# A change to a kernel

A Trainium2 kernel in Tile for eight cores. Each change is traced through the code before it is run; then its result is given, and at the end why.

## The inputs

From the reference program:

~~~python
D_MODEL = 1024
BATCH = 1
SEQ = 4096
DEPTH = 1
N_META = 16
RET_HEADS = 4
RET_WIDTH = D_MODEL // 2
RET_DV = RET_WIDTH // RET_HEADS
RET_DK = RET_DV // 2
RET_QK_WIDTH = RET_HEADS * RET_DK
CHUNK = 128
ROPE_BASE = 10000.0
POOL_WINDOWS = (2, 4, 8, 16)
POOL_GROUPS = len(POOL_WINDOWS)
POOL_WIDTH = D_MODEL // 2
POOL_CH = POOL_WIDTH // POOL_GROUPS
MIX_WIDTH = RET_WIDTH + POOL_WIDTH
IN_COLS = 2 * RET_QK_WIDTH + 2 * RET_WIDTH + POOL_WIDTH
N_GROUPS = 4
EXPERTS_PER_GROUP = 8
N_EXPERTS = N_GROUPS * EXPERTS_PER_GROUP
D_EXPERT = D_MODEL // 2
TOP_K = 2
MOE_BLOCK = 128
LN_EPS = 1e-5
GN_EPS = 1e-6
ALPHA = (2 * DEPTH) ** 0.25
BETA = (8 * DEPTH) ** -0.25
kernel_name = 'hybrid_retention_pool_hmoe'
_drawn_inputs = setup_float32
def setup_float32(seed: int = 0) -> dict:
    key = jax.random.key(0)
    ks = jax.random.split(key, 22)
    def nrm(k, shape, scale):
        return jax.random.normal(k, shape, jnp.float32) * scale
    return {
        'x': nrm(ks[0], (BATCH, SEQ, D_MODEL), 1.0),
        'meta_tokens': nrm(ks[1], (N_META, D_MODEL), 1.0),
        'ln_emb_g': 1.0 + nrm(ks[2], (D_MODEL,), 0.02),
        'ln_emb_b': nrm(ks[3], (D_MODEL,), 0.02),
        'w_in': nrm(ks[4], (DEPTH, D_MODEL, IN_COLS), D_MODEL ** -0.5),
        'pool_w': nrm(ks[5], (DEPTH, POOL_GROUPS, POOL_CH, POOL_CH), POOL_CH ** -0.5),
        'pool_b': nrm(ks[6], (DEPTH, POOL_GROUPS, POOL_CH), 0.01),
        'pool_scale': 1.0 + nrm(ks[7], (DEPTH, POOL_WIDTH), 0.02),
        'w_out': nrm(ks[8], (DEPTH, MIX_WIDTH, D_MODEL), BETA * MIX_WIDTH ** -0.5),
        'ln1_g': 1.0 + nrm(ks[9], (DEPTH, D_MODEL), 0.02),
        'ln1_b': nrm(ks[10], (DEPTH, D_MODEL), 0.02),
        'router_group_w': nrm(ks[11], (DEPTH, D_MODEL, N_GROUPS), D_MODEL ** -0.5),
        'router_group_b': nrm(ks[12], (DEPTH, N_GROUPS), 0.01),
        'router_expert_w': nrm(ks[13], (DEPTH, D_MODEL, N_EXPERTS), D_MODEL ** -0.5),
        'router_expert_b': nrm(ks[14], (DEPTH, N_EXPERTS), 0.01),
        'expert_w_gate': nrm(ks[15], (DEPTH, N_EXPERTS, D_MODEL, D_EXPERT), D_MODEL ** -0.5),
        'expert_w_up': nrm(ks[16], (DEPTH, N_EXPERTS, D_MODEL, D_EXPERT), D_MODEL ** -0.5),
        'expert_w_down': nrm(ks[17], (DEPTH, N_EXPERTS, D_EXPERT, D_MODEL), BETA * D_EXPERT ** -0.5),
        'ln2_g': 1.0 + nrm(ks[18], (DEPTH, D_MODEL), 0.02),
        'ln2_b': nrm(ks[19], (DEPTH, D_MODEL), 0.02),
    }
def setup_float32(seed=0):
    import zlib
    import numpy as np
    out = dict(_drawn_inputs(seed))
    spreads = {}
    factors = {'meta_tokens': 14.487,
     'pool_b': 7.91,
     'pool_scale': 5.467,
     'router_group_b': 19.037,
     'router_expert_b': 19.616,
     'ln2_g': 8.426,
     'ln2_b': 8.266,
     'ln_emb_b': 3.491}
    for name, (base, spread) in spreads.items():
        noise = np.random.default_rng([zlib.crc32(name.encode()), seed]).standard_normal(out[name].shape)
        drawn = base * np.exp(spread * noise) if base else spread * noise
        out[name] = __import__('jax').numpy.asarray(drawn.astype(out[name].dtype))
    for name, factor in factors.items():
        out[name] = (out[name] * factor).astype(out[name].dtype)
    return out
def setup_inputs():
    return {k: jnp.asarray(v).astype(jnp.bfloat16) for k, v in setup_float32(0).items()}
~~~

## The kernel

This version passes the check below. Parts that the changes do not touch are left out, as marked.

~~~python
import contextlib
import numpy as np
import ml_dtypes
import concourse.bass as bass
import concourse.tile as tile
from concourse import mybir
F32 = mybir.dt.float32
BF = mybir.dt.bfloat16
ALU = mybir.AluOpType
AF = mybir.ActivationFunctionType
AX = mybir.AxisListType
G8 = [list(range(8))]
P = 128
D = 1024
T = 4
NE = 32
ALPHA = 2.0 ** 0.25
# ... lines 18 to 20 left out
def _consts():
    c = {}
    h = np.arange(4)
    gam = 1.0 - 2.0 ** (-5.0 - h)
    inv = 10000.0 ** (-np.arange(32, dtype=np.float64) / 32)
    pos = np.arange(4112, dtype=np.float64)
    ang = (pos[:, None] * inv[None, :].astype(np.float32).astype(np.float64))
    cos, sin = np.cos(ang), np.sin(ang)
    cosf = np.concatenate([cos, cos], 1)
    sinf = np.concatenate([-sin, sin], 1)
    i = (pos - 16) % 128
    dq = gam[None, :] ** i[:, None]
    dk = gam[None, :] ** (-i[:, None]) * 0.125
    dec = np.concatenate([dq, dk], 1)
    full = np.stack([cosf[:, None, :] * dec[:, :, None], sinf[:, None, :] * dec[:, :, None]], 1)
    full = full.reshape(4112, 2, 512)
    c["rope"] = full[16:].reshape(4096, 1024).astype(NPBF)
    ext = np.zeros((32, 2, 256))
    ext[:16] = full[:16, :, 256:]
    c["rope_ext"] = ext.reshape(32, 512).astype(NPBF)
    wst = np.zeros((8, 128, 9, 2))
    for core in range(8):
        for half in range(2):
            for pair in range(2):
                g = gam[2 * pair + half]
                for cp in range(core):
                    wst[core, half * 64:half * 64 + 64, cp, pair] = g ** (512.0 * (core - 1 - cp))
                wst[core, half * 64:half * 64 + 64, 8, pair] = g ** (512.0 * core + 128.0)
    g128 = np.zeros((8, 128, 2))
    for half in range(2):
        for pair in range(2):
            g128[:, half * 64:half * 64 + 64, pair] = gam[2 * pair + half] ** 128.0
    em = np.zeros((8, 128, 2))
# ... lines 54 to 60 stand in the diff
            for back in range(w):
                j = ii - back
                v = 1.0 / w - (1.0 if back == 0 else 0.0)
                if j >= 0:
                    band[j, g, 0, ii] = v
                else:
                    band[128 + j, g, 1, ii] = v
                    band[32 + j, g, 2, ii] = v
    c["band"] = band.reshape(128, 4 * 3 * 128).astype(NPBF)
    m = np.zeros((128, 3, 128))
    jj, i2 = np.meshgrid(np.arange(128), np.arange(128), indexing="ij")
    m[:, 0] = (i2 >= jj)
    m[:, 1] = np.eye(128)
    m[:, 2] = (jj < i2)
    c["m128"] = m.reshape(128, 384).astype(NPBF)
    return c
class Ctx:
    pass
def load_consts(k):
    nc, cp = k.nc, k.cpool
    cs = _consts()
    k.dram = {n: nc.inline_tensor(v, name="c_" + n) for n, v in cs.items()}
    pid = k.pid
    k.mhalf = cp.tile([P, 4], F32, name="mhalf")
    nc.vector.memset(k.mhalf[:], -0.5)
    k.m128 = cp.tile([P, 3, 128], BF, name="m128")
    nc.sync.dma_start(out=k.m128[:], in_=k.dram["m128"][:, :].rearrange("p (a b) -> p a b", a=3))
    k.causal, k.ident, k.tri = k.m128[:, 0], k.m128[:, 1], k.m128[:, 2]
# ... lines 89 to 124 stand in the diff
        k.bc[n] = t_
    k.pool_w = k.apool.tile([P, 4, 128], BF, name="pool_w")
    nc.scalar.dma_start(out=k.pool_w[:], in_=k.ins["pool_w"][0].rearrange("g c d -> c g d"))
    k.w_out = k.apool.tile([P, 8, D], BF, name="w_out")
    nc.scalar.dma_start(out=k.w_out[:], in_=k.ins["w_out"][0].rearrange("(k p) c -> p k c", p=128))
    k.rw = cp.tile([P, 8, 36], BF, name="rw")
    nc.scalar.dma_start(out=k.rw[:, :, 0:4], in_=k.ins["router_group_w"][0].rearrange("(k p) c -> p k c", p=128))
    nc.scalar.dma_start(out=k.rw[:, :, 4:36], in_=k.ins["router_expert_w"][0].rearrange("(k p) c -> p k c", p=128))
# ... lines 133 to 138 stand in the diff
    for j in range(width // 512):
        nc.vector.bn_stats(out=st[:n, j], in_=src[j] if isinstance(src, list) else src[:, j * 512:(j + 1) * 512])
    mv = k.small.tile([P, 2], F32, name="mv")
    nc.vector.bn_aggr(out=mv[:n], in_=st[:n].rearrange("p a b -> p (a b)"))
    rs = k.small.tile([P, 2], F32, name="rs")
    nc.gpsimd.tensor_scalar(rs[:n, 0:1], mv[:n, 1:2], eps, None, ALU.add)
    nc.gpsimd.tensor_tensor(rs[:n, 0:1], rs[:n, 0:1], k.mhalf[:n, 0:1], ALU.pow)
    nc.vector.scalar_tensor_tensor(rs[:n, 1:2], mv[:n, 0:1], -1.0, rs[:n, 0:1], ALU.mult, ALU.mult)
    return mv, rs
def embed_tile(k, src, n, hT, off, res):
    nc = k.nc
    mv, rs = ln_stats(k, src, n, 1e-5)
    xn = k.work.tile([P, D], BF, name="xn")
    nc.vector.tensor_scalar(xn[:n], src, mv[:n, 0:1], rs[:n, 0:1], ALU.subtract, ALU.mult)
    pt = k.ptr.tile([P, 8, 128], BF, name="tr")
    for j in range(8):
        nc.tensor.transpose(pt[:, j, :n], xn[:n, j * 128:(j + 1) * 128], k.ident[:n, :n])
    for j in range(8):
        if j % 2:
            nc.vector.tensor_scalar(hT[:, j, off:off + n], pt[:, j, :n], k.cols[:, j:j + 1], k.cols[:, 8 + j:9 + j], ALU.mult, ALU.add)
        else:
            nc.scalar.activation(hT[:, j, off:off + n], pt[:, j, :n], AF.Identity, bias=k.cols[:, 8 + j:9 + j], scale=k.cols[:, j:j + 1])
    if res is not None:
        nc.gpsimd.tensor_tensor(res, xn[:n], k.bc["ln_emb_g"][:n], ALU.mult)
        nc.gpsimd.tensor_tensor(res, res, k.bc["ln_emb_b"][:n], ALU.add)
def proj(k, hT, off, n, a, b):
    nc = k.nc
    ps = k.pmm.tile([P, 512], F32, name="mm")
    for j in range(8):
        nc.tensor.matmul(ps[:n, :b - a], lhsT=hT[:, j, off:off + n], rhs=k.w_in[:, j, a:b], start=(j == 0), stop=(j == 7))
    return ps
def rope(k, ps, n, nh, tab, out):
    nc = k.nc
    w = nh * 64
    a = k.work.tile([P, 512], BF, name="ra")
    b = k.work.tile([P, 512], BF, name="rb_")
    nc.vector.tensor_tensor(a[:n, :w], ps[:n, :w], tab[:, 0, :], ALU.mult)
    pv = ps[:n, :w].rearrange("p (h s d) -> p h s d", s=2, d=32)
    bv = b[:n, :w].rearrange("p (h s d) -> p h s d", s=2, d=32)
    tv = tab[:, 1, :].rearrange("p (h s d) -> p h s d", s=2, d=32)
    for s in range(2):
        nc.vector.tensor_tensor(bv[:, :, s, :], pv[:, :, 1 - s, :], tv[:, :, s, :], ALU.mult)
    nc.gpsimd.tensor_tensor(out, a[:n, :w], b[:n, :w], ALU.add)
def phase_a(k):
    nc = k.nc
    cp = k.cpool
    pt = k.ptr.tile([P, 8, 128], BF, name="tr")
    nc.tensor.transpose(pt[:, 0, :24], k.rows[:, :], k.ident[:24, :24])
    k.cols = k.apool.tile([P, 32], F32, name="cols")
    nc.vector.tensor_copy(k.cols[:, 0:24], pt[:, 0, :24])
    nc.vector.tensor_tensor(k.cols[:, 24:28], k.cols[:, 16:20], k.cols[:, 20:24], ALU.mult)
# ... lines 190 to 204 stand in the diff
    ke = k.apool.tile([32, 256], BF, name="ke")
    rope(k, proj(k, hTe, 0, 32, 256, 512), 32, 4, k.rope_ext, ke[:])
    ve = k.apool.tile([32, 512], BF, name="ve")
    nc.scalar.copy(ve[:], proj(k, hTe, 0, 32, 512, 1024)[:32])
    kvm = k.pmm.tile([P, 512], F32, name="mm")
    for h in range(4):
        o = 64 * (h % 2)
        nc.tensor.matmul(kvm[o:o + 64, (h // 2) * 128:(h // 2) * 128 + 128], lhsT=ke[:16, h * 64:h * 64 + 64], rhs=ve[:16, h * 128:h * 128 + 128], start=True, stop=True)
    kvms = k.apool.tile([P, 2, 128], F32, name="kvms")
    nc.vector.tensor_copy(kvms[:], kvm[:, 0:256].rearrange("p (a b) -> p a b", a=2))
    kvs = []
    for t in range(T):
        qk_t = k.apool.tile([P, 512], BF, name=f"qk{t}")
        rope(k, proj(k, hT, t * 128, P, 0, 512), P, 8, k.rope[:, t], qk_t[:])
        qk.append(qk_t)
        v_t = k.apool.tile([P, 512], BF, name=f"v{t}")
        nc.scalar.copy(v_t[:], proj(k, hT, t * 128, P, 512, 1024)[:])
        v.append(v_t)
        kv = k.pmm.tile([P, 512], F32, name="mm")
        for h in range(4):
            o = 64 * (h % 2)
            nc.tensor.matmul(kv[o:o + 64, (h // 2) * 128:(h // 2) * 128 + 128], lhsT=qk_t[:, 256 + h * 64:320 + h * 64], rhs=v_t[:, h * 128:h * 128 + 128], start=True, stop=True)
        kv_s = k.apool.tile([P, 2, 128], F32, name=f"kv{t}")
        nc.scalar.copy(kv_s[:], kv[:, 0:256].rearrange("p (a b) -> p a b", a=2))
        kvs.append(kv_s)
    loc = k.apool.tile([P, 2, 128], F32, name="loc")
    for t in range(T):
        for pr in range(2):
            g = pc[:, 18 + pr:19 + pr]
            if t == 0:
                nc.gpsimd.tensor_scalar(loc[:, pr], kvs[0][:, pr], g, None, ALU.mult)
# ... lines 236 to 245 stand in the diff
        nc.vector.tensor_scalar(R[:, pr], kvms[:, pr], pc[:, 16 + pr:17 + pr], None, ALU.mult)
        for c in range(8):
            nc.vector.scalar_tensor_tensor(R[:, pr], every[:, c, pr], pc[:, 2 * c + pr:2 * c + pr + 1], R[:, pr], ALU.mult, ALU.add)
    ue = k.apool.tile([32, 512], BF, name="ue")
    nc.scalar.copy(ue[:], proj(k, hTe, 0, 32, 1536, 2048)[:32])
    for t in range(T):
        u_t = k.apool.tile([P, 512], BF, name=f"u{t}")
        nc.scalar.copy(u_t[:], proj(k, hT, t * 128, P, 1536, 2048)[:])
        u.append(u_t)
        s_t = k.apool.tile([P, 512], BF, name=f"sg{t}")
        nc.scalar.activation(s_t[:], proj(k, hT, t * 128, P, 1024, 1536)[:], AF.Silu)
        sg.append(s_t)
    k.qz = []
    for i in range(2):
        qz = k.apool.tile([P, 2, 2, 128], BF, name=f"qz{i}")
        nc.gpsimd.memset(qz[:], 0.0)
        k.qz.append(qz)
    mixT = k.apool.tile([P, 8, 512], BF, name="mixT")
    for t in range(T):
        ts = slice(t * 128, t * 128 + 128)
        pp = k.pmm.tile([P, 512], F32, name="mm")
        for g in range(4):
            cs = slice(g * 128, g * 128 + 128)
            nc.tensor.matmul(pp[:, cs], lhsT=u[t][:, cs], rhs=k.band[:, g, 0], start=True, stop=False)
            if t == 0:
                nc.tensor.matmul(pp[:, cs], lhsT=ue[:, cs], rhs=k.band[:32, g, 2], start=False, stop=True)
            else:
                nc.tensor.matmul(pp[:, cs], lhsT=u[t - 1][96:128, cs], rhs=k.band[96:128, g, 1], start=False, stop=True)
        pT = k.work.tile([P, 512], BF, name="pT")
        nc.scalar.copy(pT[:], pp[:])
        p2 = k.pmm.tile([P, 512], F32, name="mm")
        for g in range(4):
            cs = slice(g * 128, g * 128 + 128)
            nc.tensor.matmul(p2[:, cs], lhsT=k.pool_w[:, g], rhs=pT[:, cs], start=True, stop=True)
        for g in range(4):
            nc.scalar.activation(mixT[:, 4 + g, ts], p2[:, g * 128:g * 128 + 128], AF.Identity, bias=k.cols[:, 24 + g:25 + g], scale=k.cols[:, 20 + g:21 + g])
        pt = k.ptr.tile([P, 8, 128], BF, name="tr")
        for j in range(4):
            nc.tensor.transpose(pt[:, j], qk[t][:, j * 128:j * 128 + 128], k.ident)
        kT = k.work.tile([P, 2, 128], BF, name="kT")
        nc.vector.tensor_copy(kT[:], pt[:, 2:4])
        qz = k.qz[t % 2]
        nc.scalar.copy(qz[0:64, :, 0], pt[0:64, 0:2])
        nc.vector.tensor_copy(qz[64:128, :, 1], pt[64:128, 0:2])
        sc = k.pmm.tile([P, 512], F32, name="mm")
        for pr in range(2):
            nc.tensor.matmul(sc[:, pr * 256:pr * 256 + 256], lhsT=kT[:, pr], rhs=qz[:, pr].rearrange("p a b -> p (a b)"), start=True, stop=True)
        sT = k.work.tile([P, 4, 128], BF, name="sT")
        nc.vector.tensor_tensor(sT[:], sc[:].rearrange("p (h i) -> p h i", h=4), k.causal.unsqueeze(1).broadcast_to([P, 4, 128]), ALU.mult)
        Rb = k.work.tile([P, 2, 128], BF, name="Rb")
        nc.gpsimd.tensor_copy(Rb[:], R[:])
        ro = k.pmm.tile([P, 512], F32, name="mm")
        for h in range(4):
            o = 64 * (h % 2)
            hs = slice(h * 128, h * 128 + 128)
            nc.tensor.matmul(ro[:, hs], lhsT=sT[:, h], rhs=v[t][:, hs], start=True, stop=False)
            nc.tensor.matmul(ro[:, hs], lhsT=qz[:, h // 2, h % 2], rhs=Rb[:, h // 2], start=False, stop=True)
        if t < T - 1:
            for pr in range(2):
                nc.gpsimd.tensor_tensor(R[:, pr], R[:, pr], kvs[t][:, pr], ALU.add)
                nc.gpsimd.tensor_scalar(R[:, pr], R[:, pr], pc[:, 18 + pr:19 + pr], None, ALU.mult)
        st = k.small.tile([P, 4, 6], F32, name="gst")
        mv = k.small.tile([P, 4, 2], F32, name="gmv")
        for h in range(4):
            nc.vector.bn_stats(out=st[:, h], in_=ro[:, h * 128:h * 128 + 128])
            nc.vector.bn_aggr(out=mv[:, h], in_=st[:, h])
        rs = k.small.tile([P, 4], F32, name="grs")
        nc.gpsimd.tensor_scalar(rs[:], mv[:, :, 1], 1e-6, None, ALU.add)
        nc.gpsimd.tensor_tensor(rs[:], rs[:], k.mhalf[:], ALU.pow)
        rn = k.work.tile([P, 512], BF, name="rn")
        for h in range(4):
            hs = slice(h * 128, h * 128 + 128)
            nc.vector.tensor_scalar(rn[:, hs], ro[:, hs], mv[:, h, 0:1], rs[:, h:h + 1], ALU.subtract, ALU.mult)
        nc.vector.tensor_tensor(rn[:], rn[:], sg[t][:], ALU.mult)
        pt = k.ptr.tile([P, 8, 128], BF, name="tr")
# ... lines 321 to 327 stand in the diff
        for j in range(2):
            po = k.pmm.tile([P, 512], F32, name="mm")
# ... lines 330 to 342 stand in the diff
    xn = k.work.tile([P, D], BF, name="xn")
    nc.scalar.activation(xn[:], x1[:], AF.Identity, bias=rs[:, 1:2], scale=rs[:, 0:1])
# ... lines 345 to 471 stand in the diff
~~~

## The check

Each version is built for the chip and then run in the instruction-level simulator with its race detector on. The run must end, and the outputs must be finite and agree with the reference within bounds. A version can fail by a data race, a semaphore race, a deadlock, NaN or inf, wrong values, a read of memory that it has not written, or a refusal by the build. The simulator fills memory that was never written with NaN and refuses most reads of bytes that still belong to an earlier tile. Tile gives a tile its slot at its first write; tiles of one tag take their slots in the order in which the code first writes them, while other ready work may be reordered; a deadlock over slots is found when the kernel is built.

## Change 1, to the kernel above

~~~diff
--- before.py
+++ after.py
@@ -54,7 +54,7 @@
     em[:, :16, 1] = 1.0
     em[0, 16:32, 1] = 1.0
     em[1:, 16:32, 0] = 1.0
-    c["percore"] = np.concatenate([wst.reshape(8, 128, 18), g128, em], 2).reshape(8 * 128, 22).astype(np.float32)
+    c["percore"] = np.concatenate([wst.reshape(8, 128, 18), g128, em, np.broadcast_to(np.arange(8.0)[:, None, None], (8, 128, 1))], 2).reshape(8 * 128, 23).astype(np.float32)
     band = np.zeros((128, 4, 3, 128))
     for g, w in enumerate((2, 4, 8, 16)):
         for ii in range(128):
@@ -89,36 +89,40 @@
     k.xt = []
     x = k.ins["x"]
     for t in range(T):
-        xt = k.apool.tile([P, D], BF, name=f"x{t}")
+        xt = k.big.tile([P, D], BF, name=f"x{t}", offset=(32 + 2 * t) * 1024)
         nc.sync.dma_start(out=xt[:], in_=x[0, bass.ds(pid * 512 + t * 128, 128), :])
         k.xt.append(xt)
-    k.xa = k.apool.tile([32, D], BF, name="xa")
-    k.xb = k.apool.tile([32, D], BF, name="xb")
+    k.xa = k.big.tile([32, D], BF, name="xa", offset=56 * 1024)
+    k.xb = k.big.tile([32, D], BF, name="xb", offset=58 * 1024)
     mt = k.ins["meta_tokens"]
     hb = k.hbase
     for half in range(2):
         nc.sync.dma_start(out=k.xa[16 * half:16 * half + 16], in_=x[0, bass.ds(hb, 16), :])
         nc.scalar.dma_start(out=k.xb[16 * half:16 * half + 16], in_=mt[:, :])
-    k.percore = k.apool.tile([P, 22], F32, name="percore")
+    k.percore = k.cpool.tile([P, 23], F32, name="percore")
     nc.sync.dma_start(out=k.percore[:], in_=k.dram["percore"][bass.ds(pid * 128, 128), :])
+    k.me = k.percore[:, 22:23]
     k.rows = k.apool.tile([24, 128], BF, name="rows")
     nc.scalar.dma_start(out=k.rows[0:8], in_=k.ins["ln_emb_g"][:].rearrange("(k p) -> k p", p=128))
     nc.scalar.dma_start(out=k.rows[8:16], in_=k.ins["ln_emb_b"][:].rearrange("(k p) -> k p", p=128))
     nc.scalar.dma_start(out=k.rows[16:20], in_=k.ins["pool_b"][0])
     nc.scalar.dma_start(out=k.rows[20:24], in_=k.ins["pool_scale"][0].rearrange("(k p) -> k p", p=128))
-    k.w_in = k.apool.tile([P, 8, 2048], BF, name="w_in")
+    k.w_in = k.big.tile([P, 8, 2048], BF, name="w_in", offset=0)
     wi = k.ins["w_in"][0].rearrange("(k p) c -> p k c", p=128)
     for (a, b) in ((256, 512), (512, 1024), (0, 256), (1536, 2048), (1024, 1536)):
         nc.sync.dma_start(out=k.w_in[:, :, a:b], in_=wi[:, :, a:b])
     k.rope_ext = k.apool.tile([32, 2, 256], BF, name="rope_ext")
     nc.scalar.dma_start(out=k.rope_ext[:], in_=k.dram["rope_ext"][:, :].rearrange("p (a b) -> p a b", a=2))
-    k.rope = k.apool.tile([P, T, 2, 512], BF, name="rope")
+    k.rope = k.big.tile([P, T, 2, 512], BF, name="rope", offset=48 * 1024)
     nc.scalar.dma_start(out=k.rope[:], in_=k.dram["rope"][bass.ds(pid * 512, 512), :].rearrange("(t p) (a b) -> p t a b", p=128, a=2))
     k.band = k.apool.tile([P, 4, 3, 128], BF, name="band")
     nc.scalar.dma_start(out=k.band[:], in_=k.dram["band"][:, :].rearrange("p (a b c) -> p a b c", a=4, b=3))
     k.bc = {}
     for n in ("ln_emb_g", "ln_emb_b", "ln1_g", "ln1_b", "ln2_g", "ln2_b"):
-        t_ = cp.tile([P, D], BF, name="bc_" + n)
+        if n.startswith("ln_emb"):
+            t_ = k.big.tile([P, D], BF, name="bc_" + n, offset=(60 if n[-1] == "g" else 62) * 1024)
+        else:
+            t_ = cp.tile([P, D], BF, name="bc_" + n)
         src = k.ins[n]
         src = src[:] if len(src.shape) == 1 else src[0]
         nc.scalar.dma_start(out=t_[:], in_=src.partition_broadcast(128))
@@ -133,6 +137,14 @@
     k.rb = cp.tile([P, 36], BF, name="rb")
     nc.scalar.dma_start(out=k.rb[:, 0:4], in_=k.ins["router_group_b"][0].partition_broadcast(128))
     nc.scalar.dma_start(out=k.rb[:, 4:36], in_=k.ins["router_expert_b"][0].partition_broadcast(128))
+def load_experts(k):
+    nc, pid = k.nc, k.pid
+    k.wg = k.big.tile([P, 32, 512], BF, name="wg", offset=64 * 1024)
+    k.wu = k.big.tile([P, 32, 512], BF, name="wu", offset=32 * 1024)
+    k.wd = k.big.tile([P, 16, 1024], BF, name="wd", offset=0)
+    for t_, n, kk in ((k.wg, "expert_w_gate", 8), (k.wd, "expert_w_down", 4), (k.wu, "expert_w_up", 8)):
+        for g in range(4):
+            nc.sync.dma_start(out=t_[:, g * kk:(g + 1) * kk], in_=k.ins[n][0, bass.ds(pid + 8 * g, 1)].rearrange("e (k p) c -> p (e k) c", p=128))
 def ln_stats(k, src, n, eps, width=D):
     nc = k.nc
     st = k.small.tile([P, width // 512, 6], F32, name="st")
@@ -190,15 +202,15 @@
     for n in ("ln_emb_g", "ln_emb_b"):
         nc.gpsimd.tensor_scalar(k.bc[n][:], k.bc[n][:], ALPHA, None, ALU.mult)
     pc = k.percore
-    xe = k.work.tile([32, D], BF, name="xe")
+    xe = k.xa
     nc.vector.tensor_scalar(k.xb[:], k.xb[:], pc[:32, 21:22], None, ALU.mult)
     nc.vector.scalar_tensor_tensor(xe[:], k.xa[:], pc[:32, 20:21], k.xb[:], ALU.mult, ALU.add)
     hTe = k.apool.tile([P, 8, 32], BF, name="hTe")
     embed_tile(k, xe[:], 32, hTe, 0, None)
-    hT = k.apool.tile([P, 8, 512], BF, name="hT")
+    hT = k.big.tile([P, 8, 512], BF, name="hT", offset=40 * 1024)
     res = []
     for t in range(T):
-        r = k.apool.tile([P, D], BF, name=f"res{t}")
+        r = cp.tile([P, D], BF, name=f"res{t}")
         embed_tile(k, k.xt[t][:], P, hT, t * 128, r[:])
         res.append(r)
     qk, v, u, sg = [], [], [], []
@@ -236,10 +248,12 @@
             else:
                 nc.gpsimd.tensor_tensor(loc[:, pr], loc[:, pr], kvs[t][:, pr], ALU.add)
                 nc.gpsimd.tensor_scalar(loc[:, pr], loc[:, pr], g, None, ALU.mult)
-    every = k.apool.tile([P, 8, 2, 128], F32, name="every_st")
+    every = k.apool.tile([P, 8, 2, 128], BF, name="every_st")
+    locb = k.apool.tile([P, 2, 128], BF, name="locb")
+    nc.gpsimd.tensor_copy(locb[:], loc[:])
     with tc_collective(k, [every[:]]) as cc:
         (s,) = cc.sems
-        inc = cc.remote_dma_broadcast_einops(every[:], loc[:], remote_sem=s, repeat="R p a b -> S p R a b")
+        inc = cc.remote_dma_broadcast_einops(every[:], locb[:], remote_sem=s, repeat="R p a b -> S p R a b")
         cc.wait_inc(s, inc, acquire=[every[:]])
     R = k.apool.tile([P, 2, 128], F32, name="Rst")
     for pr in range(2):
@@ -321,7 +335,8 @@
         for h in range(4):
             nc.tensor.transpose(pt[:, h], rn[:, h * 128:h * 128 + 128], k.ident)
         nc.vector.tensor_copy(mixT[:, 0:4, ts], pt[:, 0:4])
-    k.h1, k.h1T = [], cp.tile([P, 8, 512], BF, name="h1T")
+    k.h1 = []
+    k.lg = k.cpool.tile([P, T, 36], F32, name="lg")
     for t in range(T):
         ts = slice(t * 128, t * 128 + 128)
         x1 = k.work.tile([P, D], F32, name="x1")
@@ -330,13 +345,19 @@
             for kk in range(8):
                 nc.tensor.matmul(po[:], lhsT=mixT[:, kk, ts], rhs=k.w_out[:, kk, j * 512:j * 512 + 512], start=(kk == 0), stop=(kk == 7))
             nc.vector.tensor_tensor(x1[:, j * 512:j * 512 + 512], po[:], res[t][:, j * 512:j * 512 + 512], ALU.add)
-        h1 = cp.tile([P, D], BF, name=f"h1_{t}")
+        h1 = res[t]
         layer_norm(k, x1, h1, "ln1_g", "ln1_b")
         k.h1.append(h1)
         pt = k.ptr.tile([P, 8, 128], BF, name="tr")
         for j in range(8):
             nc.tensor.transpose(pt[:, j], h1[:, j * 128:j * 128 + 128], k.ident)
-        nc.vector.tensor_copy(k.h1T[:, :, ts], pt[:])
+        h1T = k.work.tile([P, 8, 128], BF, name="h1T")
+        nc.vector.tensor_copy(h1T[:], pt[:])
+        ps = k.pmm.tile([P, 512], F32, name="mm")
+        for j in range(8):
+            nc.tensor.matmul(ps[:, :36], lhsT=h1T[:, j], rhs=k.rw[:, j], start=(j == 0), stop=(j == 7))
+        nc.vector.tensor_tensor(k.lg[:, t], ps[:, :36], k.rb[:], ALU.add)
+        k.ag_h1(t)
 def layer_norm(k, x1, out, g, b):
     nc = k.nc
     mv, rs = ln_stats(k, x1, P, 1e-5)
@@ -345,127 +366,360 @@
     nc.vector.tensor_tensor(xn[:], xn[:], k.bc[g][:], ALU.mult)
     nc.gpsimd.tensor_tensor(out[:], xn[:], k.bc[b][:], ALU.add)
 def router(k):
-    nc, cp = k.nc, k.cpool
-    lg = cp.tile([P, T, 36], F32, name="lg")
-    for t in range(T):
-        ps = k.pmm.tile([P, 512], F32, name="mm")
-        for j in range(8):
-            nc.tensor.matmul(ps[:, :36], lhsT=k.h1T[:, j, t * 128:t * 128 + 128], rhs=k.rw[:, j], start=(j == 0), stop=(j == 7))
-        nc.vector.tensor_tensor(lg[:, t], ps[:, :36], k.rb[:], ALU.add)
-    g = cp.tile([P, T, 8], F32, name="g8")
+    nc, mp = k.nc, k.mpool
+    lg = k.lg
+    g = mp.tile([P, T, 8], F32, name="g8")
     nc.vector.memset(g[:], -3.0e38)
     nc.vector.tensor_copy(g[:, :, 0:4], lg[:, :, 0:4])
-    gm = cp.tile([P, T, 8], F32, name="gm")
-    gi = cp.tile([P, T, 8], mybir.dt.uint32, name="gi")
+    gm = mp.tile([P, T, 8], F32, name="gm")
+    gi = mp.tile([P, T, 8], mybir.dt.uint32, name="gi")
     for t in range(T):
         nc.vector.max_with_indices(gm[:, t], gi[:, t], g[:, t])
-    k.gif = cp.tile([P, T], F32, name="gif")
+    k.gif = mp.tile([P, T], F32, name="gif")
     nc.vector.tensor_copy(k.gif[:], gi[:, :, 0])
-    d = cp.tile([P, T, 4], F32, name="gd")
+    d = mp.tile([P, T, 4], F32, name="gd")
     nc.vector.tensor_tensor(d[:], lg[:, :, 0:4], gm[:, :, 0:1].broadcast_to([P, T, 4]), ALU.subtract)
-    th = cp.tile([P, T, 4], F32, name="gth")
+    th = mp.tile([P, T, 4], F32, name="gth")
     nc.scalar.activation(th[:], d[:], AF.Tanh, scale=0.5)
-    den = cp.tile([P, T, 4], F32, name="gden")
+    den = mp.tile([P, T, 4], F32, name="gden")
     nc.vector.tensor_scalar(den[:], th[:], -1.0, 1.0, ALU.mult, ALU.add)
     nc.vector.reciprocal(den[:], den[:])
     nc.vector.scalar_tensor_tensor(th[:], th[:], 1.0, den[:], ALU.add, ALU.mult)
-    gs = cp.tile([P, T], F32, name="gs")
+    gs = mp.tile([P, T], F32, name="gs")
     nc.vector.tensor_reduce(gs[:], th[:], AX.X, ALU.add)
-    gp = cp.tile([P, T], F32, name="gp")
+    gp = mp.tile([P, T], F32, name="gp")
     nc.vector.reciprocal(gp[:], gs[:])
-    sel = cp.tile([P, T, 8], F32, name="sel")
+    sel = mp.tile([P, T, 8], F32, name="sel")
     nc.vector.memset(sel[:], 0.0)
-    oh = cp.tile([P, T, 4], F32, name="goh")
-    tmp = cp.tile([P, T, 8], F32, name="seltmp")
+    oh = mp.tile([P, T, 4], F32, name="goh")
+    tmp = mp.tile([P, T, 8], F32, name="seltmp")
     for gg in range(4):
         nc.vector.tensor_scalar(oh[:, :, gg], k.gif[:], float(gg), None, ALU.is_equal)
         nc.vector.tensor_tensor(tmp[:], lg[:, :, 4 + 8 * gg:12 + 8 * gg], oh[:, :, gg:gg + 1].broadcast_to([P, T, 8]), ALU.mult)
         nc.vector.tensor_tensor(sel[:], sel[:], tmp[:], ALU.add)
-    em = cp.tile([P, T, 8], F32, name="em")
-    ei = cp.tile([P, T, 8], mybir.dt.uint32, name="ei")
+    em = mp.tile([P, T, 8], F32, name="em")
+    ei = mp.tile([P, T, 8], mybir.dt.uint32, name="ei")
     for t in range(T):
         nc.vector.max_with_indices(em[:, t], ei[:, t], sel[:, t])
-    k.eif = cp.tile([P, T, 2], F32, name="eif")
+    k.eif = mp.tile([P, T, 2], F32, name="eif")
     nc.vector.tensor_copy(k.eif[:], ei[:, :, 0:2])
-    dd = cp.tile([P, T], F32, name="edd")
+    dd = mp.tile([P, T], F32, name="edd")
     nc.vector.tensor_tensor(dd[:], em[:, :, 0], em[:, :, 1], ALU.subtract)
-    t2 = cp.tile([P, T], F32, name="et2")
+    t2 = mp.tile([P, T], F32, name="et2")
     nc.scalar.activation(t2[:], dd[:], AF.Tanh, scale=0.5)
-    k.w12 = cp.tile([P, T, 2], F32, name="w12")
+    k.w12 = mp.tile([P, T, 2], F32, name="w12")
     nc.vector.tensor_scalar(k.w12[:, :, 0], t2[:], 0.5, 0.5, ALU.mult, ALU.add)
     nc.vector.tensor_scalar(k.w12[:, :, 1], t2[:], -0.5, 0.5, ALU.mult, ALU.add)
     nc.vector.tensor_tensor(k.w12[:], k.w12[:], gp[:].unsqueeze(2).broadcast_to([P, T, 2]), ALU.mult)
 def tc_collective(k, outs):
     return k.tc.collective(replica_groups=G8, shared_outs=outs, sems=1)
-def moe_dense(k):
-    nc, cp = k.nc, k.cpool
-    wd_ = cp.tile([P, T, 32], F32, name="wdense")
-    e1 = cp.tile([P, T, 2], F32, name="eabs")
-    nc.vector.scalar_tensor_tensor(e1[:], k.gif[:].unsqueeze(2).broadcast_to([P, T, 2]), 8.0, k.eif[:], ALU.mult, ALU.add)
-    it = cp.tile([P, 32], F32, name="iota32")
-    nc.gpsimd.iota(it[:], pattern=[[1, 32]], base=0, channel_multiplier=0, allow_small_or_imprecise_dtypes=True)
-    for t in range(T):
-        tmp = k.small.tile([P, 32], F32, name="wdt")
-        nc.vector.tensor_scalar(tmp[:], it[:], e1[:, t, 0:1], k.w12[:, t, 0:1], ALU.is_equal, ALU.mult)
-        nc.vector.tensor_scalar(wd_[:, t], it[:], e1[:, t, 1:2], k.w12[:, t, 1:2], ALU.is_equal, ALU.mult)
-        nc.vector.tensor_tensor(wd_[:, t], wd_[:, t], tmp[:], ALU.add)
-    acc = []
-    for t in range(T):
-        a = k.wpool.tile([P, D], F32, name=f"acc{t}", bufs=1)
-        nc.vector.tensor_scalar(a[:], k.h1[t][:], ALPHA, None, ALU.mult)
-        acc.append(a)
-    for e in range(NE):
-        wg = k.wpool.tile([P, 8, 512], BF, name="wg")
-        wu = k.wpool.tile([P, 8, 512], BF, name="wu")
-        wd = k.wpool.tile([P, 4, 1024], BF, name="wd")
-        nc.sync.dma_start(out=wg[:], in_=k.ins["expert_w_gate"][0, e].rearrange("(k p) c -> p k c", p=128))
-        nc.sync.dma_start(out=wu[:], in_=k.ins["expert_w_up"][0, e].rearrange("(k p) c -> p k c", p=128))
-        nc.sync.dma_start(out=wd[:], in_=k.ins["expert_w_down"][0, e].rearrange("(k p) c -> p k c", p=128))
-        aT = k.work.tile([P, 4, 512], BF, name="aT")
-        for c in range(4):
-            pg = k.pmm.tile([P, 512], F32, name="mm")
-            for j in range(8):
-                nc.tensor.matmul(pg[:], lhsT=wg[:, j, c * 128:c * 128 + 128], rhs=k.h1T[:, j], start=(j == 0), stop=(j == 7))
-            pu = k.pmm.tile([P, 512], F32, name="mm")
-            for j in range(8):
-                nc.tensor.matmul(pu[:], lhsT=wu[:, j, c * 128:c * 128 + 128], rhs=k.h1T[:, j], start=(j == 0), stop=(j == 7))
-            sgt = k.work.tile([P, 512], BF, name="sgt")
-            nc.scalar.activation(sgt[:], pg[:], AF.Silu)
-            nc.vector.tensor_tensor(aT[:, c], sgt[:], pu[:], ALU.mult)
-        for t in range(T):
+CAP = 208
+NR = 3
+NB = 12
+I32 = mybir.dt.int32
+def route(k):
+    nc, cp, mp = k.nc, k.cpool, k.mpool
+    pay = mp.tile([P, T, 4], BF, name="pay")
+    nc.vector.memset(pay[:], 0.0)
+    nc.vector.tensor_copy(pay[:, :, 0], k.gif[:])
+    nc.vector.tensor_copy(pay[:, :, 1:3], k.eif[:])
+    pt = k.ptr.tile([P, 8, 128], BF, name="tr")
+    nc.tensor.transpose(pt[:16, 0], pay[:].rearrange("p a b -> p (a b)"), k.ident)
+    payT = mp.tile([16, 128], BF, name="payT")
+    nc.vector.tensor_copy(payT[:], pt[:16, 0])
+    every = mp.tile([16, 8, 128], BF, name="every_r")
+    with tc_collective(k, [every[:]]) as cc:
+        (s,) = cc.sems
+        inc = cc.remote_dma_broadcast_einops(every[:], payT[:], remote_sem=s, repeat="R p f -> S p R f")
+        cc.wait_inc(s, inc, acquire=[every[:]])
+    def iota(name, pattern, base=0, cm=0):
+        n = 1
+        for _, c in pattern:
+            n *= c
+        t_ = mp.tile([P, n], F32, name=name)
+        nc.gpsimd.iota(t_[:], pattern=pattern, base=base, channel_multiplier=cm, allow_small_or_imprecise_dtypes=True)
+        return t_
+    k.i128 = iota("i128", [[1, 128]])
+    k.i128b = mp.tile([P, 128], BF, name="i128b")
+    nc.gpsimd.tensor_copy(k.i128b[:], k.i128[:])
+    i8 = k.i128[:, 0:8]
+    own_base = iota("own_base", [[CAP, 8], [0, 4]])
+    tile_i = iota("tile_i", [[1, 32]])
+    part_i = iota("part_i", [[0, 32]], cm=1)
+    ones = mp.tile([P, 128], BF, name="ones")
+    nc.gpsimd.memset(ones[:], 1.0)
+    onesf = mp.tile([P, 128], F32, name="onesf")
+    nc.gpsimd.memset(onesf[:], 1.0)
+    O = mp.tile([P, 2, T, 8], BF, name="O")
+    for j in range(2):
+        nc.vector.tensor_tensor(O[:, j], k.eif[:, :, j:j + 1].broadcast_to([P, T, 8]), i8.unsqueeze(1).broadcast_to([P, T, 8]), ALU.is_equal)
+    Os = mp.tile([P, T, 8], BF, name="Os")
+    nc.vector.tensor_tensor(Os[:], O[:, 0], O[:, 1], ALU.add)
+    ps = k.pmm.tile([P, 512], F32, name="mm")
+    nc.tensor.matmul(ps[:, 0:32], lhsT=k.tri, rhs=Os[:].rearrange("p a b -> p (a b)"), start=True, stop=True)
+    nc.tensor.matmul(ps[:, 32:64], lhsT=ones[:], rhs=Os[:].rearrange("p a b -> p (a b)"), start=True, stop=True)
+    rk = mp.tile([P, T, 8], F32, name="rk")
+    pre = mp.tile([P, T, 8], F32, name="rkpre")
+    tot = mp.tile([P, T, 8], F32, name="rktot")
+    nc.vector.tensor_copy(tot[:], ps[:, 32:64].rearrange("p (a b) -> p a b", a=T))
+    nc.vector.memset(pre[:, 0], 0.0)
+    for t in range(1, T):
+        nc.vector.tensor_tensor(pre[:, t], pre[:, t - 1], tot[:, t - 1], ALU.add)
+    nc.vector.tensor_tensor(rk[:], ps[:, 0:32].rearrange("p (a b) -> p a b", a=T), pre[:], ALU.add)
+    recv = mp.tile([P, 2, T], F32, name="recv")
+    tm = mp.tile([P, T, 8], F32, name="rtm")
+    rd = mp.tile([P, 2, T], F32, name="rrd")
+    for j in range(2):
+        nc.vector.tensor_tensor(tm[:], O[:, j], rk[:], ALU.mult)
+        nc.vector.tensor_reduce(recv[:, j], tm[:], AX.X, ALU.add)
+    nc.vector.tensor_scalar(rd[:], recv[:], float(CAP), 7.0 * CAP, ALU.is_ge, ALU.mult)
+    tm2 = mp.tile([P, 2, T], F32, name="rtm2")
+    nc.vector.tensor_scalar(tm2[:], recv[:], 2.0 * CAP, 7.0 * CAP, ALU.is_ge, ALU.mult)
+    nc.vector.tensor_tensor(recv[:], recv[:], rd[:], ALU.add)
+    nc.vector.tensor_tensor(recv[:], recv[:], tm2[:], ALU.add)
+    for j in range(2):
+        nc.vector.scalar_tensor_tensor(recv[:, j], k.eif[:, :, j], float(CAP), recv[:, j], ALU.mult, ALU.add)
+    k.recv_i = mp.tile([P, 2, T], I32, name="recv_i")
+    nc.vector.tensor_copy(k.recv_i[:], recv[:])
+    pt = k.ptr.tile([P, 8, 128], BF, name="tr")
+    for c in range(8):
+        nc.tensor.transpose(pt[:, c, 0:16], every[:, c], k.ident[:16, :16])
+    rt = mp.tile([P, 8, 16], F32, name="rt")
+    nc.vector.tensor_copy(rt[:], pt[:, :, 0:16])
+    rv = rt[:].rearrange("p c (t v) -> p (c t) v", v=4)
+    gv, i1, i2 = rv[:, :, 0], rv[:, :, 1], rv[:, :, 2]
+    me = k.me[:, 0:1]
+    A = mp.tile([P, 32], F32, name="A")
+    nc.vector.tensor_scalar(A[:], i1, me, None, ALU.is_equal)
+    nc.vector.scalar_tensor_tensor(A[:], i2, me, A[:], ALU.is_equal, ALU.add)
+    MA = mp.tile([P, 5, 32], BF, name="MA")
+    for g in range(4):
+        nc.vector.scalar_tensor_tensor(MA[:, g], gv, float(g), A[:], ALU.is_equal, ALU.mult)
+    nc.vector.tensor_copy(MA[:, 4], A[:])
+    ps = k.pmm.tile([P, 512], F32, name="mm")
+    MAf = MA[:].rearrange("p a b -> p (a b)")
+    nc.tensor.matmul(ps[:, 0:160], lhsT=k.tri, rhs=MAf, start=True, stop=True)
+    nc.tensor.matmul(ps[:, 256:416], lhsT=ones[:], rhs=MAf, start=True, stop=True)
+    tot = mp.tile([P, 5, 32], F32, name="tot")
+    nc.vector.tensor_copy(tot[:], ps[:, 256:416].rearrange("p (a b) -> p a b", a=5))
+    sinc = mp.tile([P, 4, 32], F32, name="sinc")
+    nc.vector.tensor_tensor_scan(sinc[:].rearrange("p a b -> p (a b)"), onesf[:], tot[:, 0:4].rearrange("p a b -> p (a b)"), 0.0, ALU.mult, ALU.add)
+    n4 = mp.tile([P, 4], F32, name="n4")
+    nc.vector.tensor_reduce(n4[:], tot[:, 0:4], AX.X, ALU.add)
+    ni = mp.tile([P, 4], I32, name="ni")
+    nc.vector.tensor_scalar(ni[:], n4[:], 127.0, None, ALU.add)
+    nc.vector.tensor_scalar(ni[:], ni[:], 7, None, ALU.arith_shift_right)
+    nb = mp.tile([P, 4], F32, name="nb")
+    nc.vector.tensor_copy(nb[:], ni[:])
+    nbc = mp.tile([P, 4], F32, name="nbc")
+    nc.vector.tensor_tensor_scan(nbc[:], onesf[:, 0:4], nb[:], 0.0, ALU.mult, ALU.add)
+    adj = mp.tile([P, 4], F32, name="adj")
+    nc.vector.tensor_tensor(adj[:], nbc[:], nb[:], ALU.subtract)
+    nc.vector.tensor_scalar(adj[:], adj[:], 128.0, None, ALU.mult)
+    nc.vector.tensor_tensor(adj[:], adj[:], n4[:], ALU.add)
+    nc.vector.tensor_tensor(adj[:], adj[:], sinc[:, :, 31], ALU.subtract)
+    sl = mp.tile([P, 4, 32], F32, name="sl")
+    nc.vector.tensor_tensor(sl[:], sinc[:], tot[:, 0:4], ALU.subtract)
+    nc.vector.tensor_tensor(sl[:], sl[:], ps[:, 0:128].rearrange("p (a b) -> p a b", a=4), ALU.add)
+    nc.vector.tensor_tensor(sl[:], sl[:], adj[:].unsqueeze(2).broadcast_to([P, 4, 32]), ALU.add)
+    nc.vector.tensor_tensor(sl[:], sl[:], MA[:, 0:4], ALU.mult)
+    slot = mp.tile([P, 32], F32, name="slot")
+    nc.vector.tensor_reduce(slot[:], sl[:].rearrange("p a b -> p b a"), AX.X, ALU.add)
+    nc.vector.scalar_tensor_tensor(slot[:], A[:], -1.0, slot[:], ALU.add, ALU.add)
+    sli = mp.tile([P, 32], I32, name="sli")
+    nc.vector.tensor_copy(sli[:], slot[:])
+    hi_i = mp.tile([P, 2, 32], I32, name="hi_i")
+    nc.vector.tensor_scalar(hi_i[:, 0], sli[:], 7, None, ALU.arith_shift_right)
+    nc.vector.tensor_scalar(hi_i[:, 1], sli[:], 127, None, ALU.bitwise_and)
+    k.hl = mp.tile([P, 2, 32], BF, name="hl")
+    nc.vector.tensor_copy(k.hl[:], hi_i[:])
+    ta = tot[:, 4].rearrange("p (o t) -> p o t", t=4)
+    pa = mp.tile([P, 8, 4], F32, name="pa")
+    nc.gpsimd.memset(pa[:, :, 0:1], 0.0)
+    for t in range(1, 4):
+        nc.gpsimd.tensor_tensor(pa[:, :, t], pa[:, :, t - 1], ta[:, :, t - 1], ALU.add)
+    rr = mp.tile([P, 32], F32, name="rr")
+    nc.vector.tensor_tensor(rr[:], ps[:, 128:160], pa[:].rearrange("p o t -> p (o t)"), ALU.add)
+    r1 = mp.tile([P, 32], F32, name="rr1")
+    r2 = mp.tile([P, 32], F32, name="rr2")
+    nc.gpsimd.tensor_scalar(r1[:], rr[:], float(CAP), 7.0 * CAP, ALU.is_ge, ALU.mult)
+    nc.gpsimd.tensor_scalar(r2[:], rr[:], 2.0 * CAP, 7.0 * CAP, ALU.is_ge, ALU.mult)
+    nc.gpsimd.tensor_tensor(rr[:], rr[:], r1[:], ALU.add)
+    nc.gpsimd.tensor_tensor(rr[:], rr[:], r2[:], ALU.add)
+    nc.gpsimd.tensor_tensor(rr[:], rr[:], own_base[:], ALU.add)
+    rri = mp.tile([P, 32], I32, name="rri")
+    nc.gpsimd.tensor_scalar(rri[:], rr[:], 1.0, None, ALU.add)
+    rhl = mp.tile([P, 2, 32], I32, name="rhl")
+    nc.vector.tensor_scalar(rhl[:, 0], rri[:], 5, None, ALU.arith_shift_right)
+    nc.vector.tensor_scalar(rhl[:, 1], rri[:], 31, None, ALU.bitwise_and)
+    k.V = mp.tile([P, 4, 32], BF, name="V")
+    nc.gpsimd.tensor_copy(k.V[:, 0], part_i[:])
+    nc.gpsimd.tensor_copy(k.V[:, 1], tile_i[:])
+    nc.gpsimd.tensor_copy(k.V[:, 2:4], rhl[:])
+    k.lo = mp.tile([P, 32, 128], BF, name="oh_lo")
+    for q in range(4):
+        qs = slice(q * 8, q * 8 + 8)
+        nc.vector.tensor_tensor(k.lo[:, qs], k.hl[:, 1, qs].unsqueeze(2).broadcast_to([P, 8, 128]), k.i128b[:].unsqueeze(1).broadcast_to([P, 8, 128]), ALU.is_equal)
+    eg = mp.tile([P, 36], F32, name="eg")
+    nc.vector.tensor_scalar(eg[:], k.i128[:, 0:36], nbc[:, 0:1], None, ALU.is_ge)
+    for g in (1, 2):
+        nc.vector.scalar_tensor_tensor(eg[:], k.i128[:, 0:36], nbc[:, g:g + 1], eg[:], ALU.is_ge, ALU.add)
+    k.egi = mp.tile([P, 40], I32, name="egi")
+    nc.vector.tensor_copy(k.egi[:, 0:36], eg[:])
+    nc.vector.tensor_copy(k.egi[:, 36:37], nbc[:, 3:4])
+    oa = mp.tile([P, 8, 32], BF, name="oa")
+    ob = mp.tile([P, 8, 32], BF, name="ob")
+    nc.vector.tensor_tensor(oa[:], i1.unsqueeze(1).broadcast_to([P, 8, 32]), i8.unsqueeze(2).broadcast_to([P, 8, 32]), ALU.is_equal)
+    nc.vector.tensor_tensor(ob[:], i2.unsqueeze(1).broadcast_to([P, 8, 32]), i8.unsqueeze(2).broadcast_to([P, 8, 32]), ALU.is_equal)
+    nc.gpsimd.tensor_tensor(oa[:], oa[:], ob[:], ALU.add)
+    pc_ = k.pmm.tile([P, 512], F32, name="mm")
+    nc.tensor.matmul(pc_[:, 0:256], lhsT=ones[:], rhs=oa[:].rearrange("p a b -> p (a b)"), start=True, stop=True)
+    cnt = mp.tile([P, 64], F32, name="cnt")
+    nc.vector.tensor_reduce(cnt[:], pc_[:, 0:256].rearrange("p (a b) -> p a b", b=4), AX.X, ALU.add)
+    mx = mp.tile([P, 1], F32, name="mxc")
+    nc.vector.tensor_reduce(mx[:], cnt[:], AX.X, ALU.max)
+    nc.vector.tensor_copy(k.egi[:, 37:38], mx[:])
+def lists(k, b0):
+    nc, mp = k.nc, k.mpool
+    oh = mp.tile([P, 32, NB], BF, name="oh_hi")
+    nc.vector.tensor_tensor(oh[:], k.hl[:, 0].unsqueeze(2).broadcast_to([P, 32, NB]), k.i128b[:, b0:b0 + NB].unsqueeze(1).broadcast_to([P, 32, NB]), ALU.is_equal)
+    rhs = mp.tile([P, 4, 32, NB], BF, name="rhs_l")
+    for v in range(4):
+        nc.vector.tensor_tensor(rhs[:, v], oh[:], k.V[:, v].unsqueeze(2).broadcast_to([P, 32, NB]), ALU.mult)
+    ps = k.pmm.tile([P, 512], F32, name="mm")
+    psv = ps[:, 0:4 * NB].rearrange("p (v b) -> p v b", v=4)
+    for i in range(32):
+        nc.tensor.matmul(psv, lhsT=k.lo[:, i], rhs=rhs[:, :, i], start=(i == 0), stop=(i == 31))
+    L = mp.tile([P, 4, NB], F32, name="L")
+    nc.vector.tensor_copy(L[:], psv)
+    tok = mp.tile([P, NB], I32, name="tok")
+    ret = mp.tile([P, NB], I32, name="ret")
+    nc.vector.scalar_tensor_tensor(tok[:], L[:, 1], 128.0, L[:, 0], ALU.mult, ALU.add)
+    nc.vector.tensor_scalar(L[:, 3], L[:, 3], -1.0, None, ALU.add)
+    nc.vector.scalar_tensor_tensor(ret[:], L[:, 2], 32.0, L[:, 3], ALU.mult, ALU.add)
+    return tok, ret
+def blocks(k, b0):
+    nc, wk = k.nc, k.mwork
+    tok, ret = lists(k, b0)
+    for b in range(NB):
+        eg = nc.values_load(k.egi[0:1, b0 + b:b0 + b + 1], engines=(mybir.EngineType.PE,), min_val=0, max_val=3, skip_runtime_bounds_check_because="computed below 4")
+        xg = wk.tile([P, D], BF, name="xg", bufs=3)
+        nc.gpsimd.indirect_dma_start(out=xg[:], out_offset=None, in_=k.h1all[:, :], in_offset=bass.IndirectOffsetOnAxis(ap=tok[:, b:b + 1], axis=0))
+        pt = k.ptr.tile([P, 8, 128], BF, name="tr")
+        for j in range(8):
+            nc.tensor.transpose(pt[:, j], xg[:, j * 128:j * 128 + 128], k.ident)
+        xT = wk.tile([P, 8, 128], BF, name="xT")
+        nc.vector.tensor_copy(xT[:], pt[:])
+        pg = k.pmm.tile([P, 512], F32, name="mm")
+        for j in range(8):
+            nc.tensor.matmul(pg[:], lhsT=xT[:, j], rhs=k.wg[:, bass.ds(eg * 8 + j, 1)], start=(j == 0), stop=(j == 7))
+        pu = k.pmm.tile([P, 512], F32, name="mm")
+        for j in range(8):
+            nc.tensor.matmul(pu[:], lhsT=xT[:, j], rhs=k.wu[:, bass.ds(eg * 8 + j, 1)], start=(j == 0), stop=(j == 7))
+        sl = wk.tile([P, 512], BF, name="silu")
+        nc.scalar.activation(sl[:], pg[:], AF.Silu)
+        a = wk.tile([P, 512], BF, name="act")
+        nc.vector.tensor_tensor(a[:], sl[:], pu[:], ALU.mult)
+        pt = k.ptr.tile([P, 8, 128], BF, name="tr")
+        for j in range(4):
+            nc.tensor.transpose(pt[:, j], a[:, j * 128:j * 128 + 128], k.ident)
+        aT = wk.tile([P, 4, 128], BF, name="aT")
+        nc.vector.tensor_copy(aT[:], pt[:, 0:4])
+        y = wk.tile([P, D], BF, name="y", bufs=3)
+        for h in range(2):
+            py = k.pmm.tile([P, 512], F32, name="mm")
+            for j in range(4):
+                nc.tensor.matmul(py[:], lhsT=aT[:, j], rhs=k.wd[:, bass.ds(eg * 4 + j, 1), h * 512:h * 512 + 512], start=(j == 0), stop=(j == 3))
+            (nc.scalar.copy if h else nc.vector.tensor_copy)(y[:, h * 512:h * 512 + 512], py[:])
+        nc.gpsimd.indirect_dma_start(out=k.sendb[:, :], out_offset=bass.IndirectOffsetOnAxis(ap=ret[:, b:b + 1], axis=0), in_=y[:], in_offset=None, oob_is_err=False)
+def moe(k):
+    nc, tc = k.nc, k.tc
+    route(k)
+    z = k.mpool.tile([P, D], BF, name="zero")
+    nc.gpsimd.memset(z[:], 0.0)
+    def clear(r):
+        rows = slice(r * 8 * CAP, (r + 1) * 8 * CAP)
+        for q in range(8 * CAP // P):
+            nc.scalar.dma_start(out=k.sendb[r * 8 * CAP + q * P:r * 8 * CAP + q * P + P, :], in_=z[:])
+    clear(0)
+    mxr = nc.values_load(k.egi[0:1, 37:38], min_val=0, max_val=512, skip_runtime_bounds_check_because="computed below 513")
+    with tc.If(mxr > CAP):
+        clear(1)
+        clear(2)
+    blocks(k, 0)
+    regs = nc.values_load(k.egi[0:1, 36:37], min_val=0, max_val=36, skip_runtime_bounds_check_because="computed below 37")
+    with tc.If(regs > NB):
+        blocks(k, NB)
+    with tc.If(regs > 2 * NB):
+        blocks(k, 2 * NB)
+    def a2a(r):
+        rows = slice(r * 8 * CAP, (r + 1) * 8 * CAP)
+        with tc_collective(k, [k.recvb[rows, :]]) as cc:
+            (s,) = cc.sems
+            inc = cc.remote_dma_broadcast_einops(k.recvb[rows, :].flatten(), k.sendb[rows, :].flatten(), remote_sem=s, rearrange="R (S c) -> S (R c)")
+            cc.wait_inc(s, inc, acquire=[k.recvb[rows, :]])
+    a2a(0)
+    for r in (1, 2):
+        with tc.If(mxr > r * CAP):
+            a2a(r)
+def combine(k, out_tile):
+    nc, wk = k.nc, k.mwork
+    for t in range(T):
+        ys = []
+        for j in range(2):
+            yg = wk.tile([P, D], BF, name=f"yg{j}")
+            nc.gpsimd.indirect_dma_start(out=yg[:], out_offset=None, in_=k.recvb[:, :], in_offset=bass.IndirectOffsetOnAxis(ap=k.recv_i[:, j, t:t + 1], axis=0))
+            ys.append(yg)
+        dg = wk.tile([P, 3, 128], BF, name="dg")
+        for j in range(2):
+            nc.vector.tensor_scalar(dg[:, j], k.ident, k.w12[:, t, j:j + 1], None, ALU.mult)
+        x2 = wk.tile([P, D], F32, name="x2")
+        for h in range(2):
+            hs = slice(h * 512, h * 512 + 512)
+            po = k.pmm.tile([P, 512], F32, name="mm")
             for j in range(2):
-                py = k.pmm.tile([P, 512], F32, name="mm")
-                for c in range(4):
-                    nc.tensor.matmul(py[:], lhsT=aT[:, c, t * 128:t * 128 + 128], rhs=wd[:, c, j * 512:j * 512 + 512], start=(c == 0), stop=(c == 3))
-                js = slice(j * 512, j * 512 + 512)
-                nc.vector.scalar_tensor_tensor(acc[t][:, js], py[:], wd_[:, t, e:e + 1], acc[t][:, js], ALU.mult, ALU.add)
-    return acc
+                nc.tensor.matmul(po[:], lhsT=dg[:, j], rhs=ys[j][:, hs], start=(j == 0), stop=(j == 1))
+            nc.vector.scalar_tensor_tensor(x2[:, hs], k.h1[t][:, hs], ALPHA, po[:], ALU.mult, ALU.add)
+        layer_norm(k, x2, out_tile[:, t], "ln2_g", "ln2_b")
 def kernel(tc, ins, outs):
     nc = tc.nc
     k = Ctx()
     k.nc, k.tc, k.ins = nc, tc, ins
     k.pid = nc.partition_id()
     k.hbase = nc.s_assert_within((k.pid * 512 + 4080) % 4096, 0, 4080)
+    k.h1all = nc.dram_tensor("h1all", [4096, D], BF)
+    k.sendb = nc.dram_tensor("sendb", [NR * 8 * CAP, D], BF)
+    k.recvb = nc.dram_tensor("recvb", [NR * 8 * CAP, D], BF)
+    def ag_h1(t):
+        dst = k.h1all[:, :].rearrange("(r t p) d -> t p r d", t=T, p=P)[t]
+        with tc_collective(k, [dst]) as cc:
+            (s,) = cc.sems
+            inc = cc.remote_dma_broadcast_einops(dst, k.h1[t][:], remote_sem=s, repeat="R p d -> S p R d", exact_deps=True)
+            cc.wait_inc(s, inc, acquire=[dst])
+    k.ag_h1 = ag_h1
     with (
         tc.sbuf_pool(name="const", bufs=1) as k.cpool,
-        tc.sbuf_pool(name="work", bufs=2) as k.work,
+        tc.sbuf_pool(name="big", bufs=1) as k.big,
         tc.sbuf_pool(name="small", bufs=4) as k.small,
         tc.psum_pool(name="pmm", bufs=6) as k.pmm,
         tc.psum_pool(name="ptr", bufs=2) as k.ptr,
-        contextlib.ExitStack() as k.stack,
     ):
-        with tc.sbuf_pool(name="apool", bufs=1) as k.apool:
+        with tc.sbuf_pool(name="work", bufs=2) as k.work, tc.sbuf_pool(name="apool", bufs=1) as k.apool:
             load_consts(k)
             phase_a(k)
-        router(k)
-        k.wpool = k.stack.enter_context(tc.sbuf_pool(name="wpool", bufs=2))
-        acc = moe_dense(k)
-        o = k.wpool.tile([P, T, D], BF, name="o", bufs=1)
-        for t in range(T):
-            layer_norm(k, acc[t], o[:, t], "ln2_g", "ln2_b")
-        every = nc.dram_tensor("every", [4096, D], BF)
-        with tc_collective(k, [every[:, :]]) as cc:
-            (s,) = cc.sems
-            inc = cc.remote_dma_broadcast_einops(every[:, :].rearrange("(r t p) d -> p r t d", p=128, t=4), o[:], remote_sem=s, repeat="R p t d -> S p R t d")
-            cc.wait_inc(s, inc, acquire=[every[:, :]])
-        nc.sync.dma_start(out=outs[0][0], in_=every[:, :])
+        with (
+            tc.sbuf_pool(name="mpool", bufs=1, reuse_waits="tile") as k.mpool,
+            tc.sbuf_pool(name="mwork", bufs=2, reuse_waits="tile") as k.mwork,
+        ):
+            k.work = k.mwork
+            load_experts(k)
+            router(k)
+            moe(k)
+            o = k.mpool.tile([P, T, D], BF, name="o")
+            combine(k, o)
+            every = nc.dram_tensor("every", [4096, D], BF)
+            with tc_collective(k, [every[:, :]]) as cc:
+                (s,) = cc.sems
+                inc = cc.remote_dma_broadcast_einops(every[:, :].rearrange("(r t p) d -> p r t d", p=128, t=4), o[:], remote_sem=s, repeat="R p t d -> S p R t d")
+                cc.wait_inc(s, inc, acquire=[every[:, :]])
+            nc.sync.dma_start(out=outs[0][0], in_=every[:, :])
~~~

### Trace

1. Hunks in diff order.
   - `percore` gains column 22, the core number.
   - `x`, `xa`, `xb`, `w_in`, `rope` and the two `bc_ln_emb` tiles move to pool `big` at fixed offsets.
   - `load_experts` places `wg` at 64 KiB, `wu` at 32 KiB and `wd` at 0.
   - `xe` becomes `xa`, `hT` goes to `big`, and `res` goes to `const`.
   - `every_st` becomes bf16 and is sent from `locb`.
   - `h1` reuses `res[t]`. Router logits and `ag_h1(t)` move into the token loop.
   - `router` tiles move to `mpool`.
   - `moe_dense` becomes `route`, `lists`, `blocks`, `moe` and `combine`, with DRAM tensors `h1all`, `sendb` and `recvb`.
   - `kernel` gets new pools.

2. Offsets in `big`.
   - `w_in` is 8·2048·2 = 32 KiB at 0, `x0..x3` are at 32–40 and `hT` is at 40–48.
   - `rope` is 4·2·512·2 = 8 KiB at 48–56. `xa`, `xb` and the two `bc` tiles fill 56–64.
   - `wd` covers 0–32, `wu` 32–64 and `wg` 64–96, each exactly 32 KiB.
   - No two live phase-A tiles overlap. Does `wu` overwrite something still needed? The users of `x`, `hT`, `rope` and `bc_ln_emb` are all in `phase_a`, written before `load_experts`. The tile releases order the loads after them.

3. Does phase A fit?
   - const: 32+768+8192+576+96+96+8192+576 = 18528.
   - big: 98304. small: 288·4 = 1152.
   - work: xn 4096, ra and rb_ 4096, pT 2048, kT 1024, sT 2048, Rb 1024, rn 2048, x1 8192, h1T 4096 = 28672.
   - apool:
     - rows 256, rope_ext 1024, band 3072, pool_w 1024, w_out 16384;
     - cols 128, hTe 512, ke 512, ve 1024, kvms 1024;
     - qk, v and kv 12288, loc 1024, every 4096, locb 512, Rst 1024, ue 1024;
     - u and sg 8192, qz 2048, mixT 8192; sum 63360.
   - Total 210016 against about 208 KiB. It fits by about 2,800 bytes.
   - The later phase has about 118 KB of const, big and small, about 35 KB of `mpool` and about 44 KB of `mwork`, which is smaller.

4. In-place uses.
   - `xe = k.xa` is written by `scalar_tensor_tensor(xe, k.xa, ..., k.xb)` with identical patterns, so each element is read before it is replaced.
   - `h1 = res[t]` is written by `layer_norm` after both halves of `x1` have read `res[t]`. The access history orders that.
   - `h1` is not written again, so the broadcast and `combine` read stable bytes.

5. State broadcast: `locb` is bf16 [P,2,128] and `every` is [P,8,2,128], matching `S p R a b`. `R` stays fp32. The rounding is about 2^-9 and `Rb` is already bf16, so the loss is small.

6. `ag_h1`.
   - `"(r t p) d -> t p r d"[t]` is [p, r, d], matching `S p R d`. Row = 512r+128t+p.
   - `wait_inc(..., acquire=[dst])` stands before any gather of `k.h1all[:, :]`, so all four slices are owned before `xg`.

7. Payload: `pay` [P,(t v)=16] is transposed into `pt[:16, 0]`, bf16 in bf16 PSUM, and copied to `payT`. The eight back-transposes use `ident[:16,:16]` and fill `pt[:, c, 0:16]`. `rv` is then (c t) by v, 32 columns. Values up to 7 are exact. The unused fourth slot is zeroed by the memset.

8. Do the two sides rank alike?
   - Receiver side: `tri` counts lower partitions and `pre` adds earlier t, so rank orders by (t, p) within an owner.
   - Sender side: `ps[:, 128:160]` plus `pa` orders by (t, p) within one source core. The order is the same.
   - Row for rank 5 at owner 3: 3·208+5 = 629 in the receiver's `recvb`. The sender writes dest·208+5, and `R (S c) -> S (R c)` puts source 3 at 3·208.
   - Rank 210 adds 7·208, giving 1664+208·3+2, the second round. Rank 511 is in round 2 and stays below 624.

9. Slots.
   - `sinc` is an inclusive scan over 4·32. `sinc - tot` plus the tile prefix plus `adj` gives block start plus rank in group.
   - `adj` is (nbc-nb)·128+n4-sinc[g,31], which removes the earlier groups' totals.
   - An inactive pair has A=0, so slot -1, hi -1 and lo 127. No hi column equals -1, so it enters no list.
   - Worst load is 4096 rows: at most 35 blocks, under 3·12.

10. PSUM groups: 0:32 with 32:64, and 0:160 with 256:416, share a bank with `start=True`. Each is a single matmul, and the Trainium skill's PSUM page says `first_mm` clears bits and not data, so the first result stands. Rings: six `mm` banks and two `tr` banks make 8. No GpSimd operand is in PSUM: `pa` reads `tot`, while `rr` is first formed on the Vector engine.

11. `lists`: 32 matmuls of one-hot values accumulate in `psv` of 48 columns. `rhl[0]` is at most about 4992>>5 = 156, exact in bf16. `tok` = 128·tile+part matches step 6. An empty lane gives tok 0, a written row, and ret = 0·32+0-1 = -1.

12. Where does ret = -1 go? The scatter has `oob_is_err=False` and no explicit bound. Padding lanes are certain, since 12 blocks always run. The flag states that an index outside `sendb` is to be dropped. The Trainium skill does not say how a negative index is compared. The printed lines show only the intent to drop, so this remains a risk and not a finding. The repeated -1 lanes would reach no row if dropped.

13. First writes of `sendb`: `clear(0)` writes 13·128 = 1664 rows, exactly round 0. Later rounds are cleared under `mxr > CAP`, and `a2a(r)` for them needs `mxr > r*CAP`. With mxr=150 only round 0 moves, and `combine` gathers only rows below 1664. Clears precede scatters on the same tensor, so the write-after-write is ordered.

14. Could cores disagree on the `If` around a collective? `cnt` is formed from `oa`, built from the gathered `rt` of all cores, so [expert, core] counts and `mx` are identical everywhere. `regs` differs per core, but its blocks hold no collective.

15. Block body, trips b=0, 6, 11.
   - `eg` is 0..3 because only nbc[0..2] are compared. `eg*8+7` ≤ 31 and `eg*4+3` ≤ 15.
   - `xg` and `y` have three slots. Each trip takes two `tr` and four `mm` tiles, consumed in written order, so no cycle of slots arises.
   - `mpool` lists with bufs=1 are rewritten by a second call only after the scatters that read `ret`.
   - The weight axis matches: `pid + 8 * g` is group g, expert pid, and `A` compares with `k.me` = pid.

16. `combine`: diagonal `dg` [128,128] times `yg` gives w·y, two matmuls per bank with start and stop set. `layer_norm` uses `k.work = k.mwork`, where `xn` is allocated. `dg[:, 2]` is never written and never read. All `o` slices are written before the final broadcast.

17. Ranking: no race, cycle or unwritten read was found. The riskiest access is the scatter with ret = -1, closed as far as printed by `oob_is_err=False`. Behind it stands the margin of about 2,800 bytes of step 3. The forecast is a pass, with those two as residual risk.

Verdict before the run: it passes the check (chance of passing: 66 in 100).

### Result

The version passed the check.

## Why change 1 passed

A near version produced NaN or inf:

~~~text
concourse.bass_interp.WorkerFailure: Worker process crashed during simulation: 2 (exit code 1), 6 (exit code 1)
Worker 2 raised bass_rust.NonfiniteError: sendb has 92160 nan elements, 43.269230769230774%
(The other workers' errors are in this exception's `raised`, and on stderr.)
~~~

From that version to this one (the hunks that bear on the fault; one other is left out):

~~~diff
--- before.py
+++ after.py
@@ -636,4 +636,15 @@
     nc, tc = k.nc, k.tc
     route(k)
+    z = k.mpool.tile([P, D], BF, name="zero")
+    nc.gpsimd.memset(z[:], 0.0)
+    def clear(r):
+        rows = slice(r * 8 * CAP, (r + 1) * 8 * CAP)
+        for q in range(8 * CAP // P):
+            nc.scalar.dma_start(out=k.sendb[r * 8 * CAP + q * P:r * 8 * CAP + q * P + P, :], in_=z[:])
+    clear(0)
+    mxr = nc.values_load(k.egi[0:1, 37:38], min_val=0, max_val=512, skip_runtime_bounds_check_because="computed below 513")
+    with tc.If(mxr > CAP):
+        clear(1)
+        clear(2)
     blocks(k, 0)
     regs = nc.values_load(k.egi[0:1, 36:37], min_val=0, max_val=36, skip_runtime_bounds_check_because="computed below 37")
~~~

The place that could break most easily is the fixed-size exchange. `a2a(0)` sends every row of `sendb[0:1664]`, but the scatters in `blocks` write only rows that tokens occupy; a padding lane has `ret` = -1 and writes none of them.

The near version had no `clear`. Its message counts 92160 NaN elements as 43.27%, so the operand held 212992 = 208·1024 elements, one destination's `CAP` slice. 92160/1024 is 90 whole rows, leaving 118 routed rows. The message does not name the destination; the reading instruction is likely the broadcast in `a2a(0)`.

Here `clear(0)` writes 13 DMAs of 128 rows, 1664 in all, before any scatter; Tile orders the overlapping writes. `clear(1)` and `clear(2)` run under `mxr > CAP`, which holds whenever `a2a(1)` or `a2a(2)` runs under `mxr > r * CAP`. `mxr` is loaded after `clear(0)` and before the two guarded clears, and every core computes it from the same gathered payload.

The deciding rule comes from the check: memory never written holds NaN, and the message shows the NaN is refused in `sendb`. `combine` gathers only rows its own tokens occupy, so on a chip the unwritten rows would likely never reach the output (not run).

The trace in hindsight. The forecast was right. Step 13 decided it: it recounted `clear(0)` as 13·128 = 1664 rows and matched the later clears to the guards of `a2a(r)`. It did not say that rows sent without having been written would be NaN, and step 17 ranked the -1 scatter above it.

Step 12 left the handling of -1 as a risk; the run shows that it did no harm in the simulator, not that those rows were dropped. The total of 210016 bytes in step 3 recounts correctly, and the build accepted the space.

To carry over. When a fixed-capacity exchange sends slots that a data-dependent scatter fills only in part, check that every sent row is written first and that each round's clearing condition covers that round's sending condition.
